# A change to a kernel

A Trainium2 kernel in raw Bass for eight cores. Each change is traced through the code before it is run; then its result is given, and at the end why.

## The inputs

From the reference program:

~~~python
D_MODEL = 1024
BATCH = 1
SEQ = 1024
DEPTH = 1
N_META = 16
HEAD_DIM = 64
CONV_WIDTH = D_MODEL // 4
CONV_HEADS = CONV_WIDTH // HEAD_DIM
CONV_K = 3
POOL_WIDTH = D_MODEL // 4
POOL_WINDOWS = (2, 4, 8, 16)
N_POOL_GROUPS = len(POOL_WINDOWS)
PG = POOL_WIDTH // N_POOL_GROUPS
ATTN_WIDTH = D_MODEL // 2
ATTN_HEADS = ATTN_WIDTH // HEAD_DIM
MIX_WIDTH = CONV_WIDTH + POOL_WIDTH + ATTN_WIDTH
IN_WIDTH = 3 * CONV_WIDTH + POOL_WIDTH + 3 * ATTN_WIDTH
D_FF = 4 * D_MODEL
Q_BLOCK = 128
EPS = 1e-6
SPLITS = (CONV_WIDTH, 2 * CONV_WIDTH, 3 * CONV_WIDTH,
          3 * CONV_WIDTH + POOL_WIDTH,
          3 * CONV_WIDTH + POOL_WIDTH + ATTN_WIDTH,
          3 * CONV_WIDTH + POOL_WIDTH + 2 * ATTN_WIDTH)
kernel_name = "hybrid_conv_pool_stickbreak_trunk"
_drawn_inputs = setup_inputs
def setup_inputs(seed: int = 0) -> dict:
    key = jax.random.key(seed)
    ks = jax.random.split(key, 12)
    f32 = jnp.float32
    nrm = lambda k, s: jax.random.normal(k, s, f32)
    return {
        "x": nrm(ks[0], (BATCH, SEQ, D_MODEL)),
        "meta_tokens": nrm(ks[1], (N_META, D_MODEL)),
        "g_mix": 1.0 + 0.02 * nrm(ks[2], (DEPTH, D_MODEL)),
        "w_in": nrm(ks[3], (DEPTH, D_MODEL, IN_WIDTH)) * D_MODEL ** -0.5,
        "w_conv": nrm(ks[4], (DEPTH, CONV_K, CONV_WIDTH)) * CONV_K ** -0.5,
        "w_pool": nrm(ks[5], (DEPTH, N_POOL_GROUPS, PG, PG)) * PG ** -0.5,
        "pool_scale": 1.0 + 0.02 * nrm(ks[6], (DEPTH, POOL_WIDTH)),
        "w_out": nrm(ks[7], (DEPTH, MIX_WIDTH, D_MODEL)) * MIX_WIDTH ** -0.5,
        "g_mlp": 1.0 + 0.02 * nrm(ks[8], (DEPTH, D_MODEL)),
        "w_up": nrm(ks[9], (DEPTH, D_MODEL, D_FF)) * D_MODEL ** -0.5,
        "w_down": nrm(ks[10], (DEPTH, D_FF, D_MODEL)) * D_FF ** -0.5,
        "g_final": 1.0 + 0.02 * nrm(ks[11], (D_MODEL,)),
    }
def setup_inputs(seed=0):
    import zlib
    import numpy as np
    out = dict(_drawn_inputs(seed))
    spreads = {}
    factors = {'meta_tokens': 2.744,
     'g_mix': 2.988,
     'pool_scale': 31.506,
     'g_mlp': 13.403,
     'g_final': 7.973}
    for name, (base, spread) in spreads.items():
        noise = np.random.default_rng([zlib.crc32(name.encode()), seed]).standard_normal(out[name].shape)
        drawn = base * np.exp(spread * noise) if base else spread * noise
        out[name] = __import__('jax').numpy.asarray(drawn.astype(out[name].dtype))
    for name, factor in factors.items():
        out[name] = (out[name] * factor).astype(out[name].dtype)
    return out
~~~

## The kernel

This version passes the check below. Parts that the changes do not touch are left out, as marked.

~~~python
from contextlib import ExitStack
import concourse.bass as bass
from concourse import mybir
F32 = mybir.dt.float32
F32R = mybir.dt.float32r
BF16 = mybir.dt.bfloat16
ALU = mybir.AluOpType
AXIS = mybir.AxisListType
ACT = mybir.ActivationFunctionType
P = 128
BANK = 512
EPS = 1e-6
CORES = 8
D, SEQ, N_META, D_FF = 1024, 1024, 16, 4096
HD, CONV, POOL, ATTN = 64, 256, 256, 512
WINDOWS = (2, 4, 8, 16)
MASKED = -float(2 ** 40)
KT = D // P
LP = N_META + SEQ
NB = SEQ // P
OWN = P // NB
HALO = 2 * OWN
PAIRS = ATTN // P
PW = 2 * P
Z_BANKS = (2, 3, 4, 7)
Z_RING = len(Z_BANKS)
Y_BANK = 5
OUT_BANKS = (6, 1)
UP_BANKS = (0, 7, 2)
TURN_BANKS = (3, 4)
H_BANKS = (3, 2, 4, 5)
SUM_BANKS = (5, 6)
V_CHUNKS = 4
Q_AT = V_CHUNKS
POOL_AT = Q_AT + PAIRS
K_AT = POOL_AT + 2
CONV_UNITS = [("cc", 0), ("cx", 0), ("cb", 0), ("cc", 1), ("cx", 1), ("cb", 1)]
CONV_AT = K_AT + PAIRS
OUT_AT = CONV_AT + len(CONV_UNITS)
DEEP_AT = OUT_AT + 3
MLP_AT = OUT_AT + KT
FG = D_FF // BANK
MLP = [("up", f, j) for j0 in (0, 2) for f in (0, 1) for j in (j0, j0 + 1)] + [("up", 2, j) for j in range(4)]
# ... lines 44 to 46 left out
CHUNKS = MLP_AT + len(MLP)
CW = 1024
WHOLE_KEYS = 3
K_SPLIT = N_META + P * WHOLE_KEYS
Q_WHOLE = PW - 2 * OWN * WHOLE_KEYS
HEAD_X = 272
HEAD_G = BANK + HEAD_X
HEAD_W = HEAD_G + D // P
ROW_RING = 4
ROW_OWN, ROW_META, ROWS = NB, NB + 1, NB + 2
G_MIX, G_MLP, SCALE, TAPS, NVEC = 0, 8, 16, 18, 24
def chunk_of(kind, f, j):
    return MLP_AT + MLP.index((kind, f, j))
def trunk(nc, head_in, xt, x_rows, vecs, w_pool, g_final, w_all, out):
    cursor = [-(-nc.sbuf_base // 64) * 64]
    def region(size):
        start = cursor[0]
        cursor[0] += -(-size // 32) * 32
        return start
    def at(name, shape, dt, offset):
        return nc.alloc_sbuf_tensor_at(name, shape, dt, offset=offset)
    XT = region(2 * KT * LP * 4)
    VR = region((NB + 1) * ATTN * 4)
    KR = region(2 * PAIRS * LP * 4)
    QR = region(2 * PAIRS * PW * 4)
    AR = region(2 * V_CHUNKS * CW * 4)
    RB = region(LP * 4)
    KF = region(2 * K_SPLIT * 4)
    RING = region(3 * 2 * CW * 4)
    RAW = region(4 * CW * 4)
    HI_LO = 2 * CW * 4
    RING_B = 3
    RING_C = 7
    FEAT = XT + RING_C * HI_LO
    xt_hl = at("xt_hl", [P, 2, KT, LP], F32R, XT)
# ... lines 82 to 86 left out
    KHALF = 2 * LP * 4
    x_pack = at("x_pack", [P, 2, KT, P], F32R, KR + 2 * KHALF)
    META_LO = 32
    x_meta = at("x_meta", [P, KT, META_LO + N_META], F32R, KR)
    v_meta = at("v_meta", [P, ATTN], F32, KR + 2048)
    diag_hi = at("diag_hi", [P, LP], F32R, KR + 4096)
    diag_lo = at("diag_lo", [P, LP], F32R, KR + 4096 + LP * 4)
    k_hl = [at(f"k_hl{p}", [P, 2, K_SPLIT], F32R, KR + p * KHALF) for p in range(PAIRS)]
    k_tail = [at(f"k_tail{p}", [P, LP - K_SPLIT], F32, KR + p * KHALF + 2 * K_SPLIT * 4) for p in range(PAIRS)]
    Q_AT_END = KR + 3 * KHALF + 2 * K_SPLIT * 4 + (LP - K_SPLIT) * 4
    q_tail = at("q_tail", [P, PAIRS, Q_WHOLE], F32, Q_AT_END)
    q_hi = at("q_hi", [P, PAIRS, PW], F32R, QR)
    q_lo = at("q_lo", [P, PAIRS, PW], F32R, QR + PAIRS * PW * 4)
    r_row = at("r_row", [P, LP], F32, RB)
    x_tok = at("x_tok", [P, D], F32, RB)
    kf = at("kf", [P, 2, K_SPLIT], F32, KF)
    ones = at("ones", [P, P], F32, KF)
# ... lines 104 to 112 left out
    later = at("later", [P, 2, 2, PW], F32, o + 20480)
# ... lines 114 to 121 left out
    g_final_b = at("g_final_b", [P, D], F32, o + 24576)
    o_sum = at("o_sum", [P, D], F32, o + 28672)
    h = at("h", [P, D], F32, VR)
    junk = at("junk", [P, D], F32, VR + 4096)
    o_buf = at("o_buf", [P, D], F32, VR + 8192)
    o_gain = at("o_gain", [P, D], F32, VR + 12288)
    o = KR + 2 * KHALF + 2 * KT * P * 4
    un = at("un", [P, NB, HALO], F32, o)
    win_a = at("win_a", [P, NB, HALO], F32, o + 1024)
    win_b = at("win_b", [P, NB, HALO], F32, o + 2048)
    pooled = at("pooled", [P, 2, P], F32, o + 3072)
    o = KR + 3 * CW * 4
    cc = at("cc", [P, NB, OWN + 2], F32, o)
    prod = at("prod", [P, NB, OWN + 2], F32, o + 576)
    r_sq = at("r_sq", [P, NB, OWN + 2], F32, o + 1152)
    conv = at("conv", [P, NB, OWN], F32, o + 1728)
# ... lines 138 to 144 left out
    raw = [at(f"raw{i}", [P, CW], F32, RAW + i * 4096) for i in range(4)]
    raw += [at(f"raw{i}", [P, CW], F32, KR + (i - 4) * 4096) for i in range(4, 7)]
    raw += [at(f"raw{i}", [P, CW], F32, KR + 2 * KHALF + (i - 7) * 4096) for i in range(7, 11)]
    EXTRA = region(3 * CW * 4)
# ... lines 149 to 151 left out
    RING_DEEP = len(ring_deep)
    def const(name, shape, dt):
        n = 1
        for s in shape[1:]:
            n *= s
        return at(name, shape, dt, region(n * (2 if dt == BF16 else 4)))
# ... lines 158 to 163 left out
    mixed = const("mixed", [P, 4, P], F32)
# ... lines 165 to 170 left out
    H_SPLITS = range(MLP_AT, MLP_AT + 6)
    RAW_AT = DEEP_AT + 1
    RAW_RING = (11, 12, 13, 14, 0, 1, 2, 3)
    RAW_DEEP = (4, 5, 6, 11, 12, 13, 14, 0, 1, 2, 7, 8, 9, 10, 3)
    def raw_slot(n):
        if n < POOL_AT:
            return n % 4
        return RAW_RING[(n - POOL_AT) % len(RAW_RING)] if n < RAW_AT else RAW_DEEP[(n - RAW_AT) % len(RAW_DEEP)]
    def raw_before(n):
        return max((i for i in range(n) if raw_slot(i) == raw_slot(n)), default=None)
    def loaded(n):
        return 16 * sum(raw_slot(i) == raw_slot(n) for i in range(n + 1))
    def parts(n):
        if n < V_CHUNKS:
            return tuple(w[:, 2 * n:2 * n + 2, :].rearrange("p k n -> p (k n)") for w in (wv_hi, wv_lo))
        hi, lo = ring_b[n % RING_B] if n < DEEP_AT else ring_deep[(n - DEEP_AT) % RING_DEEP]
        return hi[:], lo[:]
    K_CUTS = [(0, K_SPLIT), (K_SPLIT, 320), (K_SPLIT + 320, 320)]
    ROW_CUTS = [(5, N_META, BANK), (6, N_META + BANK, BANK), (7, 0, N_META)]
    K_UNITS = [("k", p, c) for p in range(PAIRS) for c in range(3)]
    UNITS = [("pool", 0), ("pool", 1)] + K_UNITS[:2] + [("map", 0)] + K_UNITS[2:] + CONV_UNITS
    UNIT_ATTN = UNITS.index(("k", 2, 0))
    UNIT_CONV = UNITS.index(("cc", 0))
    X_PARTS = [(0, 0, HEAD_X), (0, HEAD_X, 256), (0, HEAD_X + 256, LP - HEAD_X - 256)] + [(k, 0, LP) for k in range(1, KT)]
    FIRST = sum(k == 0 for k, _, _ in X_PARTS)
    WARM_STEPS = 10
    def value_raw(k):
        return head[:, 0:ATTN] if k == 0 else raw[k // 2][:, (k % 2) * ATTN:(k % 2 + 1) * ATTN]
    def x_part(i):
        k, c0, w = X_PARTS[i]
        return head[:, ATTN:ATTN + w] if i == 0 else x_raw[:, k, c0:c0 + w]
    def x_gain(k):
        return head[:, HEAD_G + k:HEAD_G + k + 1]
    TILES = [(7, 6, 5), (4,), (3,), (2,), (1,), (0,), (-1,)]
    NT = len(TILES)
    SLOTS = 2 * NT
    WHOLE_TILES = range(NT, 10)
    def split(t):
        return t not in WHOLE_TILES
    def splits_to(t):
        return sum(split(i) for i in range(t + 1))
    def carries_to(t):
        return sum(split(i) and i % NT > 0 for i in range(t + 1))
    def first(b):
        return max(b, 0)
    def width(b):
        return PW - 2 * OWN * first(b)
    def rows(b):
        return P if b >= 0 else N_META
    def keys(b):
        return slice(N_META + P * b, N_META + P * (b + 1)) if b >= 0 else slice(0, N_META)
    def offset(t, b):
        return sum(2 * width(i) for i in TILES[t % NT] if i > b)
    def cols(t):
        return sum(2 * width(i) for i in TILES[t % NT])
    def trows(t):
        return rows(TILES[t % NT][-1])
    def piece(view, t, b, a):
        o = offset(t, b) + a * width(b)
        return view[0:rows(b), o:o + width(b)]
    def both(view, t, b):
        o = offset(t, b)
        return view[0:rows(b), o:o + 2 * width(b)].rearrange("p (a n) -> p a n", a=2)
    STEPS = [(u, k) for u in range(UNIT_ATTN, len(UNITS)) for k in range(KT)]
    SHARES = {-1: 12, 0: 12, 1: 12, 2: 12, 3: 8, 4: 8, 5: 8, 6: 8, 7: 8, 8: 8}
    OUT_SLOTS = {0: 10, 1: 11, 2: 12, 3: 13}
    def steps_in(s):
        begin = sum(n for i, n in SHARES.items() if i < s)
        return STEPS[begin:begin + SHARES.get(s, 0)]
    def units_in(s):
        return [u for u, k in steps_in(s) if k == KT - 1]
    def out_in(s):
        return [k for k, i in OUT_SLOTS.items() if i == s]
    def chunk_unit(u):
        kind, i = UNITS[u][:2]
        return {"pool": POOL_AT, "k": K_AT}[kind] + i if kind in ("pool", "k") else CONV_AT + u - UNIT_CONV
    def halved(u):
        return UNITS[u][0] == "k" and UNITS[u][2] == 0
    def k_rank(u):
        return sum(halved(i) for i in range(u))
    def last_unit(n):
        return max(u for u in range(len(UNITS)) if UNITS[u][0] != "map" and chunk_unit(u) == n)
    def splits_after(u):
        return [n for n in range(POOL_AT + RING_B, DEEP_AT) if last_unit(n - RING_B) == u]
    EARLY_SPLITS = {11: (0, 1), 12: (2, 3), 13: (4,)}
    def splits_in(s):
        return ([n for u in units_in(s - 1) for n in splits_after(u)] + [DEEP_AT + i for i in EARLY_SPLITS.get(s, ())])
    SPLITS = list(range(Q_AT, POOL_AT + RING_B)) + [n for u in range(UNIT_ATTN) for n in splits_after(u)]
    SPLITS += [n for s in range(SLOTS) for n in splits_in(s)] + list(range(H_SPLITS[0], CHUNKS))
    assert sorted(SPLITS) == list(range(Q_AT, CHUNKS))
    def split_rank(n):
        return SPLITS.index(n) + 1
    def quarter(i):
        return slice((i % 2) * PW, (i % 2 + 1) * PW)
    AHEAD = 4
    LAST_TURN = chunk_of("up", FG - 1, 3) + AHEAD + 4
    UP_END = {chunk_of("up", f, 3): f for f in range(FG)}
    with ExitStack() as ctx:
        psum = ctx.enter_context(nc.psum_tensor("psum", [P, 8, BANK], F32))
        def sem(name):
            return ctx.enter_context(nc.semaphore(name))
# ... lines 272 to 274 left out
        head_loaded, wv_first_made, packed, zeros_made = sem("head_loaded"), sem("wv_first_made"), sem("packed"), sem("zeros_made")
        raw_loaded = [sem(f"raw_loaded{i}") for i in range(len(raw))]
        wv_hi_done, wv_lo_done = sem("wv_hi_done"), sem("wv_lo_done")
        consts_made, tri_made, dve_step, pool_step = sem("consts_made"), sem("tri_made"), sem("dve_step"), sem("pool_step")
        hi_done, lo_done, out_used, mlp_used = sem("hi_done"), sem("lo_done"), sem("out_used"), sem("mlp_used")
        x_hi_done, x_lo_done, sq_made, sq_zero = sem("x_hi_done"), sem("x_lo_done"), sem("sq_made"), sem("sq_zero")
        row_loaded = [sem(f"row_loaded{i}") for i in range(ROW_RING)]
        ms_ready, sd_ready, diag_made, row_ready, r_ready = (
            sem("ms_ready"), sem("sd_ready"), sem("diag_made"), sem("row_ready"), sem("r_ready"))
        r_tok_made, v_meta_made = sem("r_tok_made"), sem("v_meta_made")
        v_ready, v_saved = sem("v_ready"), sem("v_saved")
        q_part, q_saved, q_turned, q_hi_made, q_lo_made, q_tail_made = (
            sem("q_part"), sem("q_saved"), sem("q_turned"), sem("q_hi_made"), sem("q_lo_made"), sem("q_tail_made"))
        proj_ready, proj_free, k_hi_made, k_lo_made = sem("proj_ready"), sem("proj_free"), sem("k_hi_made"), sem("k_lo_made")
# ... lines 289 to 291 left out
        later_zero, later_added, sp_hi_made = sem("later_zero"), sem("later_added"), sem("sp_hi_made")
# ... lines 293 to 302 left out
        o_made = [sem("o_made0"), sem("o_made1")]
        def used(n):
            if n < POOL_AT:
                return q_part, n - Q_AT + 1
            if n < OUT_AT:
                return proj_ready, last_unit(n) + 1
            if n < MLP_AT - 2:
                return out_used, n - OUT_AT + 1
            if n < MLP_AT:
                return part_ready, 2
            kind, f, j = MLP[n - MLP_AT]
            if kind == "up" and j == 3:
                return up_ready, f + 1
            return mlp_used, sum(MLP[i][0] == "down" or MLP[i][2] < 3 for i in range(n - MLP_AT + 1))
        block = ctx.enter_context(nc.Block())
        @block.sync
        def _(sp_eng):
            def load_chunk(n):
                before = raw_before(n)
                if before is not None and before < V_CHUNKS:
                    sp_eng.wait_ge(wv_lo_done, 2 * before + 2)
                elif before is not None:
                    sp_eng.wait_ge(lo_done, split_rank(before))
                elif raw_slot(n) == 14:
                    sp_eng.wait_ge(v_ready, NB + 1)
                elif 4 <= raw_slot(n) < 11:
                    sp_eng.wait_ge(z_ready, NT if raw_slot(n) < 7 else SLOTS)
                sp_eng.dma_start(raw[raw_slot(n)][:], w_all[n]).then_inc(raw_loaded[raw_slot(n)], 16)
            def load_x(i):
                k, c0, w = X_PARTS[i]
                sp_eng.dma_start(x_raw[:, k, c0:c0 + w], xt[:, k, c0:c0 + w]).then_inc(x_loaded[i], 16)
            def load_row(i):
                if i >= ROW_RING:
                    sp_eng.wait_ge(sq_made, i - ROW_RING + 1)
                n = N_META if i == ROW_META else P
                sp_eng.dma_start(row[i % ROW_RING][0:n, :], x_rows[i, 0:n, :]).then_inc(row_loaded[i % ROW_RING], 16)
            sp_eng.dma_start(head[:], head_in).then_inc(head_loaded, 16)
            for i in range(1, FIRST):
                load_x(i)
            sp_eng.dma_start(raw[0][:, ATTN:CW], w_all[0, :, ATTN:CW]).then_inc(raw_loaded[0], 16)
            sp_eng.wait_ge(head_loaded, 16)
            load_x(FIRST)
            for j in range(1, V_CHUNKS):
                load_chunk(j)
                load_x(FIRST + 2 * j - 1)
                load_x(FIRST + 2 * j)
            sp_eng.dma_start(vec[:], vecs).then_inc(vec_loaded, 16)
            sp_eng.wait_ge(consts_made, 1)
            for g in range(len(WINDOWS)):
# ... lines 352 to 366 left out
            for n in range(2):
                sp_eng.wait_ge(o_made[n], 1)
                sp_eng.dma_start(out[:, n * BANK:(n + 1) * BANK], o_buf[:, n * BANK:(n + 1) * BANK]).then_inc(stored, 16)
            sp_eng.wait_ge(stored, 32)
        @block.gpsimd
        def _(pool):
            steps = [0]
            def link(ins):
                steps[0] += 1
                ins.then_inc(pool_step, 1)
                pool.wait_ge(pool_step, steps[0])
            nc.gpsimd.memset(pool_w[:], 0.0).then_inc(consts_made, 1)
            link(nc.gpsimd.memset(ones[:], 1.0))
            for eye in (ident, ident_bf):
# ... lines 381 to 387 left out
            link(nc.gpsimd.memset(neg_f[:], -1.0))
            nc.gpsimd.affine_select(out=neg_f[:], in_=neg_f[:], compare_op=ALU.is_gt, fill=0.0, base=1,
                                    pattern=[[-1, P]], channel_multiplier=1).then_inc(consts_made, 1)
            pool.wait_ge(wv_lo_done, 1)
            for q in (q_hi, q_lo):
                nc.gpsimd.memset(q[:].bitcast(F32), 0.0).then_inc(consts_made, 1)
            pool.wait_ge(x_lo_done, len(X_PARTS))
            nc.gpsimd.memset(q_tail[:], 0.0).then_inc(consts_made, 1)
            def split_k(u):
                _, p, c = UNITS[u]
                c0, w = K_CUTS[c]
                pool.wait_ge(k_hi_made, k_rank(u) + 1)
                nc.gpsimd.tensor_tensor(k_hl[p][:, 1, c0:c0 + w], kf[:, k_rank(u) % 2, 0:w], k_hl[p][:, 0, c0:c0 + w].bitcast(F32),
                                        ALU.subtract).then_inc(k_lo_made, 1)
            pool.wait_ge(v_ready, NB + 1)
            nc.gpsimd.memset(later[:], 0.0).then_inc(later_zero, 1)
            for u in range(UNIT_ATTN):
                if halved(u):
                    split_k(u)
            for u in units_in(-1):
                if halved(u):
                    split_k(u)
            def add_later(t):
                g, n = t // NT, t % NT
                for i, b in enumerate(TILES[n]):
# ... lines 413 to 416 left out
                    if i == 0:
                        if t == NT:
                            pool.wait_ge(s_ready, NT)
                            nc.gpsimd.memset(later[:], 0.0).then_inc(later_zero, 1)
                        pool.wait_ge(later_zero, g + 1)
                        pool.wait_ge(sp_made, t + 1)
                        if n:
                            pool.wait_ge(later_added, g * (NT - 1) + n)
                            pool.wait_ge(s_ready, t)
                            pool.wait_ge(l_lo_made, min(t, NT) - 1)
                    else:
                        pool.wait_ge(pool_step, steps[0])
                    old = later[:, n % 2 if i == 0 else (n + 1) % 2, :, o:PW]
                    ins = nc.gpsimd.tensor_tensor(later[:, (n + 1) % 2, :, o:PW], old, src, ALU.add)
# ... lines 431 to 442 left out
        def _(act):
            def split_hi(n):
                act.wait_ge(raw_loaded[raw_slot(n)], loaded(n))
                if n >= DEEP_AT + RING_C:
                    act.wait_ge(*used(n - RING_DEEP))
                elif n >= DEEP_AT:
                    act.wait_ge(proj_ready, len(UNITS))
                elif n >= Q_AT + RING_B:
                    act.wait_ge(*used(n - RING_B))
                nc.scalar.activation(parts(n)[0], raw[raw_slot(n)][:], ACT.Copy).then_inc(hi_done, 1)
            def square(i):
                n = N_META if i == ROW_META else P
                col = 0 if i == ROW_META else i + 1
                act.wait_ge(row_loaded[i % ROW_RING], 16 * (i // ROW_RING + 1))
                act.wait_ge(sq_zero, 1)
                v = row[i % ROW_RING][0:n, :]
                nc.scalar.activation(v, v, ACT.Square, accum_out=r_tok[0:n, col:col + 1]).then_inc(sq_made, 1)
            nc.scalar.preload_act_table_set("sqrt_and_others")
            for k in range(KT):
                if k == 1 or k and k % 2 == 0:
                    act.wait_ge(raw_loaded[raw_slot(k // 2)], loaded(k // 2))
                if k >= 1:
                    nc.scalar.activation(wv_hi[:, k, :], value_raw(k), ACT.Copy).then_inc(wv_hi_done, 1)
                for i, (kk, c0, w) in enumerate(X_PARTS):
                    if kk != k:
                        continue
                    act.wait_ge(head_loaded if i == 0 else x_loaded[i], 16)
                    nc.scalar.activation(xt_hl[:, 0, k, c0:c0 + w], x_part(i), ACT.Copy, scale=x_gain(k)).then_inc(x_hi_done, 1)
            for i in range(ROW_RING):
                square(i)
# ... lines 473 to 482 left out
            def save_v(b, n):
                act.wait_ge(v_ready, n + 1)
                nc.scalar.activation(v_all[:, b + 1, :], psum[:, b, :], ACT.Copy, scale=r_tok[:, b + 1:b + 2]).then_inc(v_saved, 1)
# ... lines 486 to 498 left out
            def k_high(u):
                _, p, c = UNITS[u]
                c0, w = K_CUTS[c]
                act.wait_ge(proj_free, u + 1)
                nc.scalar.activation(k_hl[p][:, 0, c0:c0 + w], kf[:, k_rank(u) % 2, 0:w], ACT.Copy).then_inc(k_hi_made, 1)
            def queries_hi():
                act.wait_ge(q_turned, 1)
                act.wait_ge(consts_made, 11)
                for j in range(2):
                    r = slice(HD * j, HD * (j + 1))
                    nc.scalar.activation(q_tail[r, :, :].rearrange("p a (b t) -> p a b t", t=2 * OWN)[..., j * OWN:(j + 1) * OWN],
                                         psum[r, 4, :].rearrange("p (a b t) -> p a b t", a=PAIRS, b=NB)[:, :, WHOLE_KEYS:, :],
                                         ACT.Copy, scale=HD ** -0.5).then_inc(q_tail_made, 1)
                    nc.scalar.activation(q_hi[r, :, :].rearrange("p a (b t) -> p (a b) t", b=NB)[:, :, j * OWN:(j + 1) * OWN],
                                         psum[r, 4, :].rearrange("p (b t) -> p b t", t=OWN), ACT.Copy,
                                         scale=HD ** -0.5).then_inc(q_hi_made, 1)
# ... lines 515 to 540 left out
            def weights(t):
                act.wait_ge(s_ready, t + 1)
                if t >= 2:
                    act.wait_ge(a_used, t - 1)
                r, w = trows(t), cols(t)
                src, dst = psum[0:r, Z_BANKS[t % Z_RING], 0:w], a_buf[0:r, t % 2, 0:w]
                nc.scalar.activation(dst, src, ACT.Exp).then_inc(a_made, 1)
            def features_hi(g):
                act.wait_ge(a_used, NT * (g + 1))
                if g == 0:
                    act.wait_ge(z_ready, NT)
                else:
                    act.wait_ge(proj_ready, len(UNITS))
                for j in range(2):
                    r = slice(HD * j, HD * (j + 1))
                    dst = feat_attn[g][r, 0].rearrange("p a (b t) -> p (a b) t", b=NB)
                    src = psum[r, Y_BANK, :].rearrange("p (b t) -> p b t", t=2 * OWN)[:, :, j * OWN:(j + 1) * OWN]
                    nc.scalar.activation(dst, src, ACT.Copy).then_inc(y_hi_made, 1)
# ... lines 559 to 572 left out
            def turned_hi(i):
                act.wait_ge(hf_made, i + 1)
                nc.scalar.activation(ht_hi[:, 2 * i:2 * i + 2, :].rearrange("p k t -> p (k t)"), hf[:, i // 2, quarter(i)],
                                     ACT.Copy).then_inc(ht_hi_made, 1)
            def mt_high(f):
                act.wait_ge(m_turned, f + 1)
                if f >= 2:
                    act.wait_ge(*used(chunk_of("down", f - 2, 3)))
                nc.scalar.activation(mt_hi[:, f % 2, :], psum[:, TURN_BANKS[f % 2], :], ACT.Copy).then_inc(mt_hi_made, 1)
# ... lines 582 to 619 left out
        def _(dve):
            steps = [0]
            def link(ins):
                steps[0] += 1
                ins.then_inc(dve_step, 1)
                dve.wait_ge(dve_step, steps[0])
            def split_lo(n):
                hi, lo = parts(n)
                dve.wait_ge(hi_done, split_rank(n))
                nc.vector.tensor_tensor(lo, raw[raw_slot(n)][:], hi.bitcast(F32), ALU.subtract).then_inc(lo_done, 1)
            nc.vector.memset(r_tok[:], 0.0).then_inc(sq_zero, 1)
            nc.vector.memset(zeros_bf[:], 0.0).then_inc(zeros_made, 1)
            dve.wait_ge(head_loaded, 16)
            nc.vector.tensor_copy(wv_hi[:, 0, :], value_raw(0)).then_inc(wv_first_made, 1)
            for k in range(KT):
# ... lines 635 to 639 left out
                for i, (kk, c0, w) in enumerate(X_PARTS):
# ... lines 641 to 643 left out
                    nc.vector.scalar_tensor_tensor(xt_hl[:, 1, k, c0:c0 + w], x_part(i), x_gain(k), xt_hl[:, 0, k, c0:c0 + w].bitcast(F32),
                                                   ALU.mult, ALU.subtract).then_inc(x_lo_done, 1)
            dve.wait_ge(consts_made, 2)
            nc.vector.tensor_scalar(neg_one[:], ones[:], -1.0, None, ALU.mult).then_inc(tri_made, 1)
            nc.vector.tensor_copy(ones_r[:], ones[:])
            dve.wait_ge(x_lo_done, len(X_PARTS))
            for x in range(2):
                src = xt_hl[:, x, :, N_META:LP].rearrange("p k (b t) -> p k b t", t=P)[..., P - OWN:P]
                nc.vector.tensor_copy(x_pack[:, x].rearrange("p k (b t) -> p k b t", t=OWN), src.bitcast(F32)).then_inc(packed, 1)
            for x, c in ((0, slice(0, META_LO)), (1, slice(META_LO, META_LO + N_META))):
                src = xt_hl[:, x, :, 0:c.stop - c.start]
                nc.vector.tensor_copy(x_meta[:, :, c], src.bitcast(F32)).then_inc(packed, 1)
            dve.wait_ge(consts_made, 8)
            nc.vector.tensor_copy(neg_tri[:], neg_f[:]).then_inc(tri_made, 1)
            dve.wait_ge(vec_loaded, 16)
            def own(n):
                return r_row[:, N_META:LP].rearrange("p (b t) -> p b t", t=P)[:, :, P - n:P]
            def unit_psum(u, n):
                return psum[:, u % 2, 0:NB * n].rearrange("p (b t) -> p b t", b=NB)
            split_lo(Q_AT)
            dve.wait_ge(sq_made, ROWS)
            nc.vector.tensor_scalar(r_tok[:], r_tok[:], 1.0 / D, EPS, ALU.mult, ALU.add).then_inc(ms_ready, 1)
            dve.wait_ge(sd_ready, 1)
            nc.vector.reciprocal(r_tok[:], r_tok[:]).then_inc(r_tok_made, 1)
# ... lines 668 to 670 left out
            for r, d in ((r_tok_hi, diag_hi), (r_tok_lo, diag_lo)):
                nc.vector.tensor_tensor(d[:, N_META:LP].rearrange("p (b t) -> p b t", t=P),
                                        r[:, 1:NB + 1].bitcast(F32).unsqueeze(2).broadcast_to([P, NB, P]),
                                        ident[:].unsqueeze(1).broadcast_to([P, NB, P]), ALU.mult).then_inc(diag_made, 1)
                nc.vector.tensor_scalar(d[0:N_META, 0:N_META], ident[0:N_META, 0:N_META], r[0:N_META, 0:1].bitcast(F32), None,
                                        ALU.mult).then_inc(diag_made, 1)
            for n in (Q_AT + 1, Q_AT + 2):
                split_lo(n)
# ... lines 679 to 688 left out
            def save_k(u):
                _, p, c = UNITS[u]
                c0, w = K_CUTS[c]
                dve.wait_ge(proj_ready, u + 1)
                if halved(u):
                    if k_rank(u) >= 2:
                        dve.wait_ge(k_lo_made, k_rank(u) - 1)
                    dst = kf[:, k_rank(u) % 2, 0:w]
                else:
                    dst = k_tail[p][:, c0 - K_SPLIT:c0 - K_SPLIT + w]
                nc.vector.tensor_tensor(dst, psum[:, u % 2, 0:w], r_row[:, c0:c0 + w], ALU.mult).then_inc(proj_free, 1)
            def queries_lo():
                for j in range(2):
                    r = slice(HD * j, HD * (j + 1))
                    hi, lo = (q[r, :, :].rearrange("p a (b t) -> p (a b) t", b=NB)[:, :, j * OWN:(j + 1) * OWN]
                              for q in (q_hi, q_lo))
                    dve.wait_ge(q_hi_made, j + 1)
                    nc.vector.scalar_tensor_tensor(lo, psum[r, 4, :].rearrange("p (b t) -> p b t", t=OWN), HD ** -0.5,
                                                   hi.bitcast(F32), ALU.mult, ALU.subtract).then_inc(q_lo_made, 1)
            def mix_pool(u, j):
                link(nc.vector.tensor_tensor(un[:], unit_psum(u, HALO), own(HALO), ALU.mult))
                nc.vector.sem_inc(proj_free, 1)
                H = HALO
# ... lines 712 to 718 left out
                    ins = nc.vector.scalar_tensor_tensor(
                        pooled[r, j, :].rearrange("p (b t) -> p b t", b=NB), sums[r, :, OWN:H], 1.0 / WINDOWS[2 * j + i],
                        un[r, :, OWN:H], ALU.mult, ALU.subtract)
                    link(ins)
                nc.vector.sem_inc(pooled_made, 1)
            def mix_conv(u, kind, j):
                n = OWN if kind == "cb" else OWN + 2
                both = psum[:, u % 2, 0:2 * NB * n].rearrange("p (s b t) -> p b t s", s=2, b=NB)
                if (kind, j) == ("cc", 0):
                    dve.wait_ge(z_ready, NT)
                    link(nc.vector.tensor_tensor(r_sq[:], own(OWN + 2), own(OWN + 2), ALU.mult))
                dst = {"cc": cc, "cx": prod, "cb": mixed[:, j, :].rearrange("p (b t) -> p b t", b=NB)}[kind]
                link(nc.vector.tensor_reduce(dst[:], both, AXIS.X, ALU.add))
                nc.vector.sem_inc(proj_free, 1)
                if kind == "cc":
                    link(nc.vector.tensor_tensor(cc[:], cc[:], r_sq[:], ALU.mult))
                elif kind == "cx":
                    link(nc.vector.tensor_tensor(prod[:], prod[:], cc[:], ALU.mult))
                else:
                    link(nc.vector.tensor_tensor(dst, dst, conv[:], ALU.mult))
            def convolve(j):
                w = [vec[:, TAPS + 3 * j + i:TAPS + 3 * j + i + 1] for i in range(3)]
                link(nc.vector.tensor_scalar(conv[:], prod[:, :, 0:OWN], w[0], None, ALU.mult))
                for i in (1, 2):
                    link(nc.vector.scalar_tensor_tensor(conv[:], prod[:, :, i:i + OWN], w[i], conv[:], ALU.mult, ALU.add))
                link(nc.vector.tensor_tensor(conv[:], conv[:], own(OWN), ALU.mult))
            def save_mixer(u):
                kind, j = UNITS[u]
                dve.wait_ge(proj_ready, u + 1)
                if kind == "map":
                    for j in range(2):
                        link(nc.vector.tensor_scalar(mixed[:, 2 + j, :], psum[:, u % 2, j * P:(j + 1) * P],
                                                     vec[:, SCALE + j:SCALE + j + 1], None, ALU.mult))
                    nc.vector.sem_inc(proj_free, 1)
                elif kind == "pool":
                    mix_pool(u, j)
                else:
                    mix_conv(u, kind, j)
            def split_mixed():
                dve.wait_ge(proj_ready, len(UNITS))
                link(nc.vector.tensor_copy(feat_mixed[:, 0], mixed[:]))
                nc.vector.tensor_tensor(feat_mixed[:, 1], mixed[:], feat_mixed[:, 0].bitcast(F32),
                                        ALU.subtract).then_inc(mixed_split, 1)
# ... lines 762 to 795 left out
            def features_lo(g):
                for j in range(2):
                    r = slice(HD * j, HD * (j + 1))
                    hi = feat_attn[g][r, 0].rearrange("p a (b t) -> p (a b) t", b=NB)
                    lo = feat_attn[g][r, 1].rearrange("p a (b t) -> p (a b) t", b=NB)
                    src = psum[r, Y_BANK, :].rearrange("p (b t) -> p b t", t=2 * OWN)[:, :, j * OWN:(j + 1) * OWN]
                    dve.wait_ge(y_hi_made, 2 * g + j + 1)
                    nc.vector.tensor_tensor(lo, src, hi.bitcast(F32), ALU.subtract).then_inc(y_lo_made, 1)
# ... lines 804 to 822 left out
            def add_h(i):
                c = slice(i * PW, (i + 1) * PW)
                dve.wait_ge(part_ready, i // 2 + 1)
                nc.vector.tensor_tensor(h[:, c], psum[:, OUT_BANKS[i // 2], quarter(i)], x_tok[:, c], ALU.add).then_inc(h_added, 1)
            def gain_h(i):
                g = vec[:, G_MLP + 2 * i:G_MLP + 2 * i + 2].unsqueeze(2).broadcast_to([P, 2, P])
                dve.wait_ge(h_turned, i + 1)
                nc.vector.tensor_tensor(hf[:, i // 2, quarter(i)].rearrange("p (k t) -> p k t", k=2),
                                        psum[:, H_BANKS[i], 0:PW].rearrange("p (k t) -> p k t", k=2), g,
                                        ALU.mult).then_inc(hf_made, 1)
            def turned_lo(i):
                hi = ht_hi[:, 2 * i:2 * i + 2, :].rearrange("p k t -> p (k t)")
                dve.wait_ge(ht_hi_made, i + 1)
                nc.vector.tensor_tensor(ht_lo[:, 2 * i:2 * i + 2, :].rearrange("p k t -> p (k t)"), hf[:, i // 2, quarter(i)],
                                        hi.bitcast(F32), ALU.subtract).then_inc(ht_lo_made, 1)
            def mt_low(f):
                dve.wait_ge(mt_hi_made, f + 1)
                nc.vector.tensor_tensor(mt_lo[:, f % 2, :], psum[:, TURN_BANKS[f % 2], :], mt_hi[:, f % 2, :].bitcast(F32),
                                        ALU.subtract).then_inc(mt_lo_made, 1)
# ... lines 842 to 879 left out
        def _(pe):
            def wait_chunk(n):
                pe.wait_ge(lo_done, split_rank(n))
            def value_step(b, bank, k):
                c, m = keys(b), rows(b)
                for i, (x, w) in enumerate(((0, wv_hi), (0, wv_lo), (1, wv_hi))):
                    ins = nc.tensor.matmul(psum[0:m, bank, :], xt_hl[:, x, k, c], w[:, k, :], start=(k == 0 and i == 0),
                                           stop=(k == KT - 1 and i == 2))
                if k == KT - 1:
                    ins.then_inc(v_ready, 1)
            def row_stats():
                pe.wait_ge(diag_made, 4)
                pe.wait_ge(v_saved, NB)
                for bank, c0, w in ROW_CUTS:
                    n = N_META if w == N_META else P
                    for i, d in enumerate((diag_hi, diag_lo)):
                        ins = nc.tensor.matmul(psum[:, bank, 0:w], ones_r[0:n, :], d[0:n, c0:c0 + w], start=(i == 0), stop=(i == 1))
                ins.then_inc(row_ready, 1)
# ... lines 898 to 918 left out
            def own_columns(x, n):
                return x[..., N_META:LP].rearrange("p s (b t) -> p s b t", t=P)[:, :, :, P - n:P]
            pe.wait_ge(v_saved, 4)
            def queries(j):
                n = Q_AT + j
                wait_chunk(n)
                hi, lo = parts(n)
                for k in (2 * j, 2 * j + 1):
                    c = slice((k % 2) * ATTN, (k % 2 + 1) * ATTN)
                    for i, (x, w) in enumerate(((0, hi), (0, lo), (1, hi))):
                        ins = nc.tensor.matmul(psum[:, 3, :], x_pack[:, x, k, :], w[:, c], start=(k == 0 and i == 0),
                                               stop=(k == KT - 1 and i == 2))
                ins.then_inc(q_part, 1)
            for j in range(PAIRS - 1):
                queries(j)
            row_stats()
            queries(PAIRS - 1)
            def turn_q():
                pe.wait_ge(q_saved, 1)
                pe.wait_ge(v_saved, 5)
                for p in range(PAIRS):
                    ins = nc.tensor.transpose(psum[:, 4, p * P:(p + 1) * P], q_tok[:, p * P:(p + 1) * P], ident[:])
                ins.then_inc(q_turned, 1)
            def project(u, k):
                if UNITS[u][0] == "map":
                    if k == 0:
                        pe.wait_ge(pooled_made, 2)
                        pe.wait_ge(map_loaded, 16 * len(WINDOWS))
                        pe.wait_ge(proj_free, u - 1)
                        for j in range(2):
                            ins = nc.tensor.matmul(psum[:, u % 2, j * P:(j + 1) * P], pool_w[:, j, :], pooled[:, j, :],
                                                   start=True, stop=True, skip_group_check=True)
                        ins.then_inc(proj_ready, 1)
                    return
                kind, n = UNITS[u][0], chunk_unit(u)
                if k == 0:
                    wait_chunk(n)
                    if u >= 2:
                        pe.wait_ge(proj_free, u - 1)
                    else:
                        pe.wait_ge(v_saved, u + 1)
                hi, lo = (w[:, k * P:(k + 1) * P] for w in parts(n))
                if kind == "k":
                    c0, w = K_CUTS[UNITS[u][2]]
                    dst, x_hi, x_lo = psum[:, u % 2, 0:w], xt_hl[:, 0, k, c0:c0 + w], xt_hl[:, 1, k, c0:c0 + w]
                    passes = ((hi, x_hi), (hi, x_lo), (lo, x_hi))
                elif kind == "pool":
                    x = own_columns(xt_hl[:, :, k, :], HALO)
                    dst = psum[:, u % 2, 0:NB * HALO]
                    passes = ((hi, x[:, 0]), (hi, x[:, 1]), (lo, x[:, 0]))
                else:
                    t = OWN if kind == "cb" else OWN + 2
                    x, n_hi = own_columns(xt_hl[:, :, k, :], t), NB * t
                    nc.tensor.matmul(psum[:, u % 2, 0:2 * n_hi], hi, x, start=(k == 0), stop=(k == KT - 1), skip_group_check=True)
                    ins = nc.tensor.matmul(psum[:, u % 2, 0:n_hi], lo, x[:, 0], start=False, stop=(k == KT - 1),
                                           skip_group_check=True)
                    passes = ()
                for i, (w, x) in enumerate(passes):
                    ins = nc.tensor.matmul(dst, w, x, start=(k == 0 and i == 0), stop=(k == KT - 1 and i == len(passes) - 1))
                if k == KT - 1:
                    ins.then_inc(proj_ready, 1)
            def logits(t):
                g, bank = t // NT, Z_BANKS[t % Z_RING]
# ... lines 982 to 1101 left out
            def turn_h(i):
                pe.wait_ge(h_added, i + 1)
                pe.wait_ge(a_made, SLOTS)
                for k in range(2):
                    c = i * PW + k * P
                    ins = nc.tensor.transpose(psum[:, H_BANKS[i], k * P:(k + 1) * P], h[:, c:c + P], ident[:])
                ins.then_inc(h_turned, 1)
            def up(f, j):
                n = chunk_of("up", f, j)
                wait_chunk(n)
                pe.wait_ge(ht_lo_made, j + 1)
                if j == 0 and f >= 3:
                    pe.wait_ge(relu_made, f - 2)
                hi, lo = parts(n)
                for k in range(2):
                    for i, (x, w) in enumerate(((ht_hi, hi), (ht_hi, lo), (ht_lo, hi))):
                        ins = nc.tensor.matmul(psum[:, UP_BANKS[f % 3], :], x[:, 2 * j + k, :], w[:, k * BANK:(k + 1) * BANK],
                                               start=(j == 0 and k == 0 and i == 0), stop=(j == 3 and k == 1 and i == 2))
                ins.then_inc(up_ready if j == 3 else mlp_used, 1)
            def turn_m(f):
                pe.wait_ge(m_squared, f + 1)
                if f >= 2:
                    pe.wait_ge(mt_lo_made, f - 1)
                else:
                    pe.wait_ge(ht_lo_made, 2 * f + 2)
                for k in range(4):
                    ins = nc.tensor.transpose(psum[:, TURN_BANKS[f % 2], k * P:(k + 1) * P], m_buf[:, f % 2, k * P:(k + 1) * P], ident[:])
                ins.then_inc(m_turned, 1)
# ... lines 1130 to 1168 left out
def program(nc):
    def array(name, shape, kind="ExternalInput"):
        return nc.dram_tensor(name, shape, F32, kind=kind).ap()
    trunk(nc, array("head", [P, HEAD_W]), array("xt", [P, KT, LP]), array("x_rows", [ROWS, P, D]), array("vecs", [P, NVEC]),
          array("w_pool", [len(WINDOWS), HD, HD]), array("g_final", [D]), array("w_all", [CHUNKS, P, CW]),
          array("out", [P, D], "ExternalOutput"))
    return nc
# ... lines 1176 to 1179 left out
    def tiles(w):
        return np.asarray(w).reshape(-1, P, w.shape[-1]).transpose(1, 0, 2)
    def flat(w):
        return np.ascontiguousarray(w).reshape(P, CW)
# ... lines 1184 to 1187 left out
    for kind, j in [("pool", 0), ("pool", 1)] + [("k", p) for p in range(PAIRS)] + CONV_UNITS:
        chunks.append(flat(win[:, :, col[kind] + j * P:col[kind] + (j + 1) * P]))
    chunks += [flat(wout[:, k, :]) for k in range(KT)]
    for kind, f, j in MLP:
# ... lines 1192 to 1223 left out
~~~

## The check

Each version is built for the chip and then run in the instruction-level simulator with its race detector on. The run must end, and the outputs must be finite and agree with the reference within bounds. A version can fail by a data race, a semaphore race, a deadlock, NaN or inf, wrong values, a read of memory that it has not written, or a refusal by the build. The simulator fills memory that was never written with NaN and refuses most reads of bytes that still belong to an earlier tile.

## Change 1, to the kernel above

~~~diff
--- before.py
+++ after.py
@@ -93,8 +93,10 @@
     diag_lo = at("diag_lo", [P, LP], F32R, KR + 4096 + LP * 4)
     k_hl = [at(f"k_hl{p}", [P, 2, K_SPLIT], F32R, KR + p * KHALF) for p in range(PAIRS)]
     k_tail = [at(f"k_tail{p}", [P, LP - K_SPLIT], F32, KR + p * KHALF + 2 * K_SPLIT * 4) for p in range(PAIRS)]
-    Q_AT_END = KR + 3 * KHALF + 2 * K_SPLIT * 4 + (LP - K_SPLIT) * 4
-    q_tail = at("q_tail", [P, PAIRS, Q_WHOLE], F32, Q_AT_END)
+    K_END = 2 * K_SPLIT * 4 + (LP - K_SPLIT) * 4
+    q_tail = at("q_tail", [P, PAIRS, Q_WHOLE], F32, KR + 2 * KHALF + K_END)
+    OWN_X = NB * (OWN + 2)
+    x_own = [at("x_own0", [P, KT // 2, OWN_X], F32, KR + 3 * KHALF + K_END), at("x_own1", [P, KT // 2, OWN_X], F32, region(KT // 2 * OWN_X * 4))]
     q_hi = at("q_hi", [P, PAIRS, PW], F32R, QR)
     q_lo = at("q_lo", [P, PAIRS, PW], F32R, QR + PAIRS * PW * 4)
     r_row = at("r_row", [P, LP], F32, RB)
@@ -125,7 +127,7 @@
     junk = at("junk", [P, D], F32, VR + 4096)
     o_buf = at("o_buf", [P, D], F32, VR + 8192)
     o_gain = at("o_gain", [P, D], F32, VR + 12288)
-    o = KR + 2 * KHALF + 2 * KT * P * 4
+    o = KR + 3 * KHALF
     un = at("un", [P, NB, HALO], F32, o)
     win_a = at("win_a", [P, NB, HALO], F32, o + 1024)
     win_b = at("win_b", [P, NB, HALO], F32, o + 2048)
@@ -204,7 +206,7 @@
     TILES = [(7, 6, 5), (4,), (3,), (2,), (1,), (0,), (-1,)]
     NT = len(TILES)
     SLOTS = 2 * NT
-    WHOLE_TILES = range(NT, 10)
+    WHOLE_TILES = range(NT, 7)
     def split(t):
         return t not in WHOLE_TILES
     def splits_to(t):
@@ -250,14 +252,18 @@
         return sum(halved(i) for i in range(u))
     def last_unit(n):
         return max(u for u in range(len(UNITS)) if UNITS[u][0] != "map" and chunk_unit(u) == n)
+    def whole(n):
+        return CONV_AT <= n < OUT_AT
+    def ring_turn(n):
+        return n - RING_B - (len(CONV_UNITS) if n >= OUT_AT else 0)
     def splits_after(u):
-        return [n for n in range(POOL_AT + RING_B, DEEP_AT) if last_unit(n - RING_B) == u]
-    EARLY_SPLITS = {11: (0, 1), 12: (2, 3), 13: (4,)}
+        return [n for n in range(POOL_AT + RING_B, CONV_AT) if last_unit(ring_turn(n)) == u]
+    EARLY_SPLITS = {2: (-3,), 3: (-2,), 5: (-1,), 11: (0, 1), 12: (2, 3), 13: (4,)}
     def splits_in(s):
         return ([n for u in units_in(s - 1) for n in splits_after(u)] + [DEEP_AT + i for i in EARLY_SPLITS.get(s, ())])
     SPLITS = list(range(Q_AT, POOL_AT + RING_B)) + [n for u in range(UNIT_ATTN) for n in splits_after(u)]
     SPLITS += [n for s in range(SLOTS) for n in splits_in(s)] + list(range(H_SPLITS[0], CHUNKS))
-    assert sorted(SPLITS) == list(range(Q_AT, CHUNKS))
+    assert sorted(SPLITS) == [n for n in range(Q_AT, CHUNKS) if not whole(n)]
     def split_rank(n):
         return SPLITS.index(n) + 1
     def quarter(i):
@@ -278,6 +284,7 @@
         consts_made, tri_made, dve_step, pool_step = sem("consts_made"), sem("tri_made"), sem("dve_step"), sem("pool_step")
         hi_done, lo_done, out_used, mlp_used = sem("hi_done"), sem("lo_done"), sem("out_used"), sem("mlp_used")
         x_hi_done, x_lo_done, sq_made, sq_zero = sem("x_hi_done"), sem("x_lo_done"), sem("sq_made"), sem("sq_zero")
+        own_made = sem("own_made")
         row_loaded = [sem(f"row_loaded{i}") for i in range(ROW_RING)]
         ms_ready, sd_ready, diag_made, row_ready, r_ready = (
             sem("ms_ready"), sem("sd_ready"), sem("diag_made"), sem("row_ready"), sem("r_ready"))
@@ -321,6 +328,8 @@
                 before = raw_before(n)
                 if before is not None and before < V_CHUNKS:
                     sp_eng.wait_ge(wv_lo_done, 2 * before + 2)
+                elif before is not None and whole(before):
+                    sp_eng.wait_ge(*used(before))
                 elif before is not None:
                     sp_eng.wait_ge(lo_done, split_rank(before))
                 elif raw_slot(n) == 14:
@@ -391,16 +400,16 @@
             pool.wait_ge(wv_lo_done, 1)
             for q in (q_hi, q_lo):
                 nc.gpsimd.memset(q[:].bitcast(F32), 0.0).then_inc(consts_made, 1)
-            pool.wait_ge(x_lo_done, len(X_PARTS))
+            pool.wait_ge(q_part, PAIRS)
             nc.gpsimd.memset(q_tail[:], 0.0).then_inc(consts_made, 1)
+            pool.wait_ge(v_ready, NB + 1)
+            nc.gpsimd.memset(later[:], 0.0).then_inc(later_zero, 1)
             def split_k(u):
                 _, p, c = UNITS[u]
                 c0, w = K_CUTS[c]
                 pool.wait_ge(k_hi_made, k_rank(u) + 1)
                 nc.gpsimd.tensor_tensor(k_hl[p][:, 1, c0:c0 + w], kf[:, k_rank(u) % 2, 0:w], k_hl[p][:, 0, c0:c0 + w].bitcast(F32),
                                         ALU.subtract).then_inc(k_lo_made, 1)
-            pool.wait_ge(v_ready, NB + 1)
-            nc.gpsimd.memset(later[:], 0.0).then_inc(later_zero, 1)
             for u in range(UNIT_ATTN):
                 if halved(u):
                     split_k(u)
@@ -448,7 +457,7 @@
                 elif n >= DEEP_AT:
                     act.wait_ge(proj_ready, len(UNITS))
                 elif n >= Q_AT + RING_B:
-                    act.wait_ge(*used(n - RING_B))
+                    act.wait_ge(*used(ring_turn(n)))
                 nc.scalar.activation(parts(n)[0], raw[raw_slot(n)][:], ACT.Copy).then_inc(hi_done, 1)
             def square(i):
                 n = N_META if i == ROW_META else P
@@ -650,6 +659,10 @@
             for x in range(2):
                 src = xt_hl[:, x, :, N_META:LP].rearrange("p k (b t) -> p k b t", t=P)[..., P - OWN:P]
                 nc.vector.tensor_copy(x_pack[:, x].rearrange("p k (b t) -> p k b t", t=OWN), src.bitcast(F32)).then_inc(packed, 1)
+            for x, src in enumerate((xt_hl[:, :, :KT // 2, N_META:LP], xt_hl[:, :, KT // 2:, N_META:LP])):
+                src = src.bitcast(F32).rearrange("p x k (b t) -> p x k b t", t=P)[..., P - OWN - 2:P]
+                dst = x_own[x][:].rearrange("p k (b t) -> p k b t", t=OWN + 2)
+                nc.vector.tensor_tensor(dst, src[:, 0], src[:, 1], ALU.add).then_inc(own_made, 1)
             for x, c in ((0, slice(0, META_LO)), (1, slice(META_LO, META_LO + N_META))):
                 src = xt_hl[:, x, :, 0:c.stop - c.start]
                 nc.vector.tensor_copy(x_meta[:, :, c], src.bitcast(F32)).then_inc(packed, 1)
@@ -722,20 +735,17 @@
                     link(ins)
                 nc.vector.sem_inc(pooled_made, 1)
             def mix_conv(u, kind, j):
-                n = OWN if kind == "cb" else OWN + 2
-                both = psum[:, u % 2, 0:2 * NB * n].rearrange("p (s b t) -> p b t s", s=2, b=NB)
+                src = unit_psum(u, OWN + 2)
                 if (kind, j) == ("cc", 0):
                     dve.wait_ge(z_ready, NT)
                     link(nc.vector.tensor_tensor(r_sq[:], own(OWN + 2), own(OWN + 2), ALU.mult))
-                dst = {"cc": cc, "cx": prod, "cb": mixed[:, j, :].rearrange("p (b t) -> p b t", b=NB)}[kind]
-                link(nc.vector.tensor_reduce(dst[:], both, AXIS.X, ALU.add))
+                if kind == "cc":
+                    link(nc.vector.tensor_tensor(cc[:], src, r_sq[:], ALU.mult))
+                elif kind == "cx":
+                    link(nc.vector.tensor_tensor(prod[:], src, cc[:], ALU.mult))
+                else:
+                    link(nc.vector.tensor_tensor(mixed[:, j, :].rearrange("p (b t) -> p b t", b=NB), src[:, :, 2:], conv[:], ALU.mult))
                 nc.vector.sem_inc(proj_free, 1)
-                if kind == "cc":
-                    link(nc.vector.tensor_tensor(cc[:], cc[:], r_sq[:], ALU.mult))
-                elif kind == "cx":
-                    link(nc.vector.tensor_tensor(prod[:], prod[:], cc[:], ALU.mult))
-                else:
-                    link(nc.vector.tensor_tensor(dst, dst, conv[:], ALU.mult))
             def convolve(j):
                 w = [vec[:, TAPS + 3 * j + i:TAPS + 3 * j + i + 1] for i in range(3)]
                 link(nc.vector.tensor_scalar(conv[:], prod[:, :, 0:OWN], w[0], None, ALU.mult))
@@ -952,27 +962,30 @@
                     return
                 kind, n = UNITS[u][0], chunk_unit(u)
                 if k == 0:
-                    wait_chunk(n)
+                    if whole(n):
+                        pe.wait_ge(raw_loaded[raw_slot(n)], loaded(n))
+                        pe.wait_ge(own_made, 2)
+                    else:
+                        wait_chunk(n)
                     if u >= 2:
                         pe.wait_ge(proj_free, u - 1)
                     else:
                         pe.wait_ge(v_saved, u + 1)
+                if whole(n):
+                    ins = nc.tensor.matmul(psum[:, u % 2, 0:OWN_X], raw[raw_slot(n)][:, k * P:(k + 1) * P], x_own[k // (KT // 2)][:, k % (KT // 2), :],
+                                           start=(k == 0), stop=(k == KT - 1))
+                    if k == KT - 1:
+                        ins.then_inc(proj_ready, 1)
+                    return
                 hi, lo = (w[:, k * P:(k + 1) * P] for w in parts(n))
                 if kind == "k":
                     c0, w = K_CUTS[UNITS[u][2]]
                     dst, x_hi, x_lo = psum[:, u % 2, 0:w], xt_hl[:, 0, k, c0:c0 + w], xt_hl[:, 1, k, c0:c0 + w]
                     passes = ((hi, x_hi), (hi, x_lo), (lo, x_hi))
-                elif kind == "pool":
+                else:
                     x = own_columns(xt_hl[:, :, k, :], HALO)
                     dst = psum[:, u % 2, 0:NB * HALO]
                     passes = ((hi, x[:, 0]), (hi, x[:, 1]), (lo, x[:, 0]))
-                else:
-                    t = OWN if kind == "cb" else OWN + 2
-                    x, n_hi = own_columns(xt_hl[:, :, k, :], t), NB * t
-                    nc.tensor.matmul(psum[:, u % 2, 0:2 * n_hi], hi, x, start=(k == 0), stop=(k == KT - 1), skip_group_check=True)
-                    ins = nc.tensor.matmul(psum[:, u % 2, 0:n_hi], lo, x[:, 0], start=False, stop=(k == KT - 1),
-                                           skip_group_check=True)
-                    passes = ()
                 for i, (w, x) in enumerate(passes):
                     ins = nc.tensor.matmul(dst, w, x, start=(k == 0 and i == 0), stop=(k == KT - 1 and i == len(passes) - 1))
                 if k == KT - 1:
~~~

### Trace

1. Hunks in order.
 - `q_tail` moves to KR+2·KHALF+K_END; `x_own0` and `x_own1` are new.
 - `un`, `win_a`, `win_b`, `pooled` move to KR+3·KHALF.
 - `WHOLE_TILES` becomes `range(NT, 7)`.
 - `whole`, `ring_turn`, `splits_after`, `EARLY_SPLITS` and the assert change the split schedule.
 - `own_made` is a new semaphore; `load_chunk` gains a `used(before)` wait.
 - Pool waits `q_part` before the `q_tail` memset; the `later` memset moves above `split_k`.
 - `split_hi` uses `ring_turn`.
 - DVE fills `x_own`.
 - `mix_conv` loses its reduce.
 - `project` gets an fp32 path for conv chunks, banks 0 and 1.

2. Byte map in KR. KHALF = 2·1040·4 = 8320, K_SPLIT = 400, K_END = 3200+2560 = 5760, so each half has 2560 spare bytes. `q_tail` is 4·160·4 = 2560 at 22400..24960, exactly after `k_tail2`. `x_own0` is 4·144·4 = 2304 at 30720..33024, after `k_tail3`; KR ends at 33280. `un`..`pooled` are now 24960..29056. None of these three overlap one another.

3. `q_tail` against `x_pack`: `x_pack` is 16640..24832, so 22400..24832 is shared. Does the memset race with the query matmuls? `pool.wait_ge(q_part, PAIRS)` needs four increments, one from each `queries(j)`, the last after the final read of `x_pack`. Could the later memset block that fourth increment? `queries` waits for `v_saved` and `wait_chunk`; the visible consumer of count 11, `queries_hi`, first waits `q_turned`, which comes after the queries. Neither race nor cycle.

4. `x_own0` takes 2304 of the bytes of the old `q_tail`, which Pool wrote after `x_lo_done` reached `len(X_PARTS)`. DVE passes the same wait before its adds, so any input staging there is finished to the same degree. The placement of `x_raw` and `row` is in left-out lines. A later occupant is `raw10` (28928..33024), loaded only behind `z_ready` ≥ SLOTS = 14. Unit 20, the last reader of `x_own`, is projected in slot 8; logits 13 reuses the bank of tile 9, so it comes later, and the Trainium skill's TensorE page says matmuls complete in program order. `k_high` and `save_k` for pair 3 end at 30720, just below.

5. `un` and `pooled` overlap `k_hl3` (24960..28160) and `k_tail3`. The first pair-3 unit is u=12, while `map` is u=4. `k_high(12)` waits `proj_free` 13, and DVE reaches `save_k(13)` after its own linked pool work and after `proj_ready` 14, which follows the map matmuls' read of `pooled`. Ordered.

6. New adds on DVE. `src[:, 0]` is [128,4,8,18] with steps 1040, 128, 1; `dst` is 4·144 contiguous. Three free dimensions fit the three 3-D patterns the Trainium skill's DVE scalar-operands page gives for tensor_tensor; both inputs start at partition 0. The last column of block 7 is 16+7·128+127 = 1039, in bounds. `xt_hl` was written on this engine and the `x_lo_done` wait precedes the read; lo depends on hi. The output is hi+lo, the gained x in fp32. Both increments go to `own_made`, and PE waits for 2.

7. Split schedule. POOL_AT=8, K_AT=10, CONV_AT=14, OUT_AT=20, DEEP_AT=23, MLP_AT=28. `splits_after` covers 11,12,13 with turns 8,9,10, last units 0,1,5, all below UNIT_ATTN=9. The early entries add 20 at slot 2, 21 at slot 3, 22 at slot 5. The sorted list is 4..13 and 20 up: the assert holds. Ring slots: 20%3=2 follows 11, 21%3=0 follows 12, 22%3=1 follows 13, matching `ring_turn` = n−9. `used` gives `proj_ready` 9, 12, 15. Units 9..20 take 8 steps each: unit 11 ends in slot 0, unit 14 in slot 2. No early split waits for work scheduled behind it.

8. Raw slots. Chunks 14..19 sit in slots 2,3,11,12,13,14 and are now read by PE until their unit ends. Successors 22,23,27,28,29,30 have `raw_before` equal to 14..19, so `used(before)` asks `proj_ready` 16..21. First: load 22 waits for unit 15, done in slot 3, while its split is in slot 5. Last: load 30 waits 21, slot 8. Chunk 24 onward already had to wait `z_ready`. Is a `split_rank` of a conv chunk still asked anywhere? In `load_chunk` the `whole(before)` branch comes first, and in `project` `wait_chunk` is skipped; `.index` would otherwise raise at build. The remaining SP lines, 352 to 366, are left out, as is slot 14's address.

9. PE wait value: slot 2 carries 2, 6, 14, so `loaded(14)` = 48; load 22 on the same semaphore cannot start before unit 15 has consumed it. One DMA in flight per semaphore, so the count is exact.

10. The conv matmul: F32 `raw` 128×128 by F32 `x_own` 128×144, output `psum[:, u % 2, 0:144]` in one bank, start at k=0 and stop at k=7. Units 15 and 16 use banks 1 and 0, gated by `proj_free` u−1. `k // 4` picks the half, `k % 4` the row, all in range. Both operands have one dtype, as the existing `pool_w`/`pooled` product does.

11. `mix_conv`: `unit_psum(u, 18)` reads 144 columns as [8,18]. cc = c·r², prod = x·cc, and for cb `src[:, :, 2:]` gives the 16 owned tokens times `conv`, which already holds the last r factor. Each `link` waits for the read before `sem_inc(proj_free, 1)`, once per unit. One PSUM input per instruction. The algebra matches the removed reduce form.

12. `WHOLE_TILES = range(7, 7)` is empty, so tiles 7..9 take the split path. Does `add_later` outrun the new carries? For t=9 it waits `l_lo_made` 6 only, whereas tile 8's carry would be the seventh. It also waits `s_ready` 9, meaning tile 8's suffix sum; if that sum consumes the split carry, the carry has been read. The consuming code in suffix_sums, softplus and weigh is left out, so this rests on `split`, `splits_to` and `carries_to` being used uniformly; tiles 10..13 already exercised that path in group 1.

13. Space: growth is 2304 bytes per partition for `x_own1`. Printed regions sum to 219840, plus `mixed` 2048; the other constants and `sbuf_base` are left out, so the total cannot be formed. The limit is not far off, and remains a residual risk.

14. Weighing: no visible fault. The riskiest new access is the PE's direct read of `raw` for conv chunks, closed by `sp_eng.wait_ge(*used(before))`; next is `q_tail` over `x_pack`, closed by `pool.wait_ge(q_part, PAIRS)`. The forecast is a pass, with doubt left on space and the hidden attention code.

Verdict before the run: it passes the check (chance of passing: 79 in 100).

### Result

The version passed the check.

## Why change 1 passed

A near version failed with a data race:

~~~text
RaceCondition: Single-core race (core 0)
WRITE(un_103) without proper synchronization with prior op WRITE(q_tail_71) which is Pool instruction #21, but this WRITE is only synchronized with Pool instructions through #18.
Prior Instruction I-420 :  PL Memset wait:S[q_part]>=4 out=[dt.float32@q_tail_71_set:[[640, 128], [1, 640]]] mode=Const constant=0  update:S[consts_made]++1
Current Instruction I-1189 : DVE TensorTensor wait:S[proj_ready]>=1 out=[dt.float32@un_103_set:[[256, 128], [1, 256]]] in=[dt.float32@psum_set:[[4096, 128], [1, 256]], dt.float32@r_row_76_set+112:[[1040, 128], [128, 8], [1, 32]]] op=AluOpType.mult  update:S[dve_step]++1
~~~

From that version to this one:

~~~diff
--- before.py
+++ after.py
@@ -128,5 +128,5 @@
     o_buf = at("o_buf", [P, D], F32, VR + 8192)
     o_gain = at("o_gain", [P, D], F32, VR + 12288)
-    o = KR + 2 * KHALF + 2 * KT * P * 4
+    o = KR + 3 * KHALF
     un = at("un", [P, NB, HALO], F32, o)
     win_a = at("win_a", [P, NB, HALO], F32, o + 1024)
~~~

A place that was easy to break was the new home of `q_tail`. It runs from KR+16640+5760 = KR+22400 for 2560 bytes, to KR+24960. The line that keeps it clear is `o = KR + 3 * KHALF`: 3·8320 = 24960, so `un` starts exactly where `q_tail` ends.

In the near version `o = KR + 2 * KHALF + 2 * KT * P * 4` put `un` at KR+24832, over the last 128 bytes of `q_tail`. The message names this pair: `WRITE(un_103)` by DVE and the Pool memset I-420 of `q_tail_71`, held by `S[q_part]>=4`. DVE's write waited for `S[proj_ready]>=1`, and it was ordered with Pool only through #18, not #21. The rule comes from the message: two writes to shared bytes need an ordering.

In the parent kernel both lines stood without overlap: `q_tail` at KR+30720, and `un` to `pooled` ending at KR+28928. After the move, `pool.wait_ge(q_part, PAIRS)` orders the memset after the reads of `x_pack`, which shares KR+22400 to KR+24832. Removing that wait was not run.

On a chip. No chip run of this version is shown, and a pass in the simulator leaves that open.

The trace in hindsight. The forecast was right. Step 2 decided it: its byte map puts `q_tail` at 22400..24960 and `un` to `pooled` at 24960..29056, the very pair that the near version raced on. Step 3 closed the overlap with `x_pack`. One clause of step 6 is false as written: this engine writes only `xt_hl[:, 1]`, while ScalarE writes the other half in `nc.scalar.activation(xt_hl[:, 0, k, c0:c0 + w], ...)`. The step's conclusion stands, because each low half is computed from its high half, as the step itself says. The result settles step 13's doubt on space (219840 recounts from the printed regions) and step 12's on the newly split tiles, as far as the check goes. Step 12 rested on left-out attention code, and step 4's placing of logits 13 after unit 20 on a kernel loop that is not printed.

To carry over. When a buffer moves into the spare bytes of an overlaid region, recompute the start and end of every other view placed there by an offset, since a neighbour's start may be reckoned from a different base and fall a few bytes inside it.
